# A change to a kernel

A Trainium2 kernel in raw Bass. Each change is traced through the code before it is run; then its result is given, and at the end why.

## The inputs

From the reference program:

~~~python
D_MODEL = 1024
BATCH = 1
SEQ = 256
DEPTH = 1
CHUNK = 64
CONV_CH = D_MODEL
CONV_K = 31
D_INNER = 2 * D_MODEL
HEAD_DIM = 64
N_HEADS = D_INNER // HEAD_DIM
N_GROUPS = 8
HEADS_PER_GROUP = N_HEADS // N_GROUPS
D_STATE = 128
SSM_CONV_K = 4
XBC_CH = D_INNER + 2 * N_GROUPS * D_STATE
FFN_HIDDEN = ((8 * D_MODEL // 3 + 255) // 256) * 256
RMS_EPS = 1e-6
LN_EPS = 1e-5
OFF_Z = 2 * CONV_CH
OFF_XBC = OFF_Z + D_INNER
OFF_DT = OFF_XBC + XBC_CH
OFF_GATE = OFF_DT + N_HEADS
IN_COLS = OFF_GATE + 2 * D_MODEL
LRU_HEADS = 16
LRU_HEAD_DIM = 64
D_LRU = LRU_HEADS * LRU_HEAD_DIM
SC_GROUPS = 8
SC_GROUP_DIM = 64
D_SC = SC_GROUPS * SC_GROUP_DIM
D_MIX = D_LRU + D_SC
D_IN = 2 * D_LRU + 3 * D_SC
LRU_CONV_WIDTH = 4
SC_CONV_WIDTH = 3
RG_C = 8.0
D_FF = 3 * D_MODEL
FFN_CONV_WIDTH = 3
EPS = 1e-6
_drawn_inputs = setup_inputs
def setup_inputs(seed=0):
    out = dict(first_inputs(seed))
    for name, value in second_inputs(seed + 1).items():
        if name != "x":
            out[name + "_2"] = value
    return out
def setup_inputs(seed=0):
    import zlib
    import numpy as np
    out = dict(_drawn_inputs(seed))
    spreads = {}
    factors = {'gate_b': 8.0,
     'glu_b': 4.783,
     'conv_ln_b': 5.726,
     'conv_pw_b': 3.452,
     'ssm_conv_b': 2.689,
     'norm1_g_2': 5.926,
     'lru_conv_b_2': 27.568,
     'lru_ba_2': 64.0,
     'lru_bx_2': 64.0,
     'norm2_g_2': 46.376,
     'final_g_2': 7.493}
    for name, (base, spread) in spreads.items():
        noise = np.random.default_rng([zlib.crc32(name.encode()), seed]).standard_normal(out[name].shape)
        drawn = base * np.exp(spread * noise) if base else spread * noise
        out[name] = jnp.asarray(drawn.astype(out[name].dtype))
    for name, factor in factors.items():
        out[name] = (out[name] * factor).astype(out[name].dtype)
    return out
~~~

## The kernel

This version passes the check below. Parts that the changes do not touch are left out, as marked.

~~~python
from contextlib import ExitStack
import numpy as np
import concourse.bass as bass
from concourse import mybir
F32 = mybir.dt.float32
F32R = mybir.dt.float32r
ALU = mybir.AluOpType
ACT = mybir.ActivationFunctionType
P = 128
T = 256
D = 1024
KD = D // P
TT = T // P
PIECE = 8 * P
RING = 8
LEAD = 6
# ... lines 17 to 19 left out
CONV_K = 31
PAD = CONV_K - 1
GROUPS = 8
HEADS = 32
HPG = HEADS // GROUPS
HD = 64
D_INNER = 2 * D
SSM_K = 4
# ... lines 28 to 36 left out
FFN_K = 3
# ... lines 38 to 40 left out
GLU0 = 0
SSM0 = GLU0 + 2 * KD
# ... lines 43 to 52 left out
UP1 = MIX0 + KD
DOWN1 = UP1 + 2 * KF
LRUX0 = DOWN1 + KF
SC0 = LRUX0 + KD
LRUG0 = SC0 + 3 * KSC
OUT2 = LRUG0 + KD
# ... lines 59 to 65 stand in the diff
DOWN1_REST = KF - 2 * KD
PARAMS = [("mix_pre_g", KD), ("glu_b", 2 * KD), ("conv_dw_w", KD * CONV_K), ("conv_dw_b", KD),
          ("conv_ln_g", KD), ("conv_ln_b", KD), ("conv_pw_b", KD), ("ssm_conv_w", 32 * SSM_K),
          ("ssm_conv_b", 32), ("d_skip", 16), ("ssm_norm_g", 16), ("gate_b", 2 * KD), ("mix_post_g", KD),
          ("ffn_pre_g", KD), ("ffn_post_g", KD), ("norm1_g_2", KD), ("lru_conv_w_2", KD * LRU_K),
          ("lru_conv_b_2", KD), ("lru_ba_2", KD), ("lru_bx_2", KD), ("lru_lambda_2", KD),
          ("sc_conv_w_2", KSC * SC_K), ("norm2_g_2", KD), ("ffn_conv_w_2", 2 * KF2 * FFN_K),
          ("final_g_2", KD), ("dt_bias", 1), ("a_log", 1)]
AT = {}
NPAR = 0
for _name, _n in PARAMS:
    AT[_name] = NPAR
# ... lines 78 to 102 left out
    return sum(q not in NATIVE for q in range(p)) + 1 + (6 if p < GATES0 else 8) * turn
STAGED_FFN1 = KD
class Count:
    def __init__(self, sem):
        self.sem, self.n, self.turn = sem, 0, None
    def value(self):
        return self.n if self.turn is None else self.n + self.per * self.turn
    def up(self, instruction):
        instruction.then_inc(self.sem, 1)
        self.n += 1
        return self.value()
    def enter(self, turn, per):
        self.turn, self.per, self.start = turn, per, self.n
# ... lines 116 to 118 left out
def hybrid_kernel(nc, x_in, weights, params_in, w_dt, lru_w, consts, out):
    cs_dram = nc.dram_tensor("cs_dram", [HEADS + HPG, T], F32).ap()
    stack = ExitStack()
    with stack:
        def sb(name, shape, dt=F32, scope=stack):
            return scope.enter_context(nc.sbuf_tensor(name, shape, dt))
        def sem(name):
            return stack.enter_context(nc.semaphore(name))
        raw = sb("raw", [P, RING, PIECE])
# ... lines 128 to 130 left out
        h_hi = sb("h_hi", [P, KD, T], F32R)
        h_lo = sb("h_lo", [P, KD, T], F32R)
        par = sb("par", [P, NPAR])
# ... lines 134 to 141 left out
        stage2 = sb("stage2", [P, 2, T])
        sp = sb("sp", [P, 8, KD])
        ident = cst[:, 0:P]
# ... lines 145 to 157 left out
        s3 = ExitStack()
        gates = sb("gates", [P, 2 * KD, T], scope=s3)
# ... lines 160 to 165 left out
        cbm = sb("cbm", [P, 3 * P], scope=s3)
        y = sb("y", [P, 2, T], scope=s3)
        ysq = sb("ysq", [P, 2, T], scope=s3)
        yn = sb("yn", [P, 2, T], scope=s3)
        mixed = sb("mixed", [P, KD, T], scope=s3)
        hf = mixed
# ... lines 172 to 177 stand in the diff
        hid_lo = sb("hid_lo", [P, KF2, T], F32R, s4)
        stage3 = sb("stage3", [P, 2, T], scope=s4)
        s4.close()
        s5 = ExitStack()
        ig = sb("ig", [P, KD, T], scope=s5)
        a_t = sb("a_t", [P, KD, T], scope=s5)
# ... lines 184 to 193 left out
        rs, rs2 = mean[:, :], sq_sum[:, 1, :]
        A = [stack.enter_context(nc.psum_tensor(f"A{i}", [P, 512], F32)) for i in range(4)]
        B = stack.enter_context(nc.psum_tensor("B", [P, 4, 512], F32))
# ... lines 197 to 214 left out
        up1_sums, up1_rstd = B[:, 3, 0:TT], B[:, 3, T:2 * T]
# ... lines 216 to 220 left out
        def block_bank(c):
            return A[1 + c % 2]
        def sc_bank(n):
            return SC_BANKS[n % 6]
        loaded = [sem(f"loaded{i}") for i in range(RING)]
        x_loaded = [sem("x_loaded0"), sem("x_loaded1")]
# ... lines 227 to 232 stand in the diff
        mean_ready, scale_ready, rstd_ready = sem("mean_ready"), sem("scale_ready"), sem("rstd_ready")
        staged, stage_hi, operand_ready = sem("staged"), sem("stage_hi"), sem("operand_ready")
        act_steps, dve_steps, pool_steps = sem("act_steps"), sem("dve_steps"), sem("pool_steps")
# ... lines 236 to 242 stand in the diff
        cb_ready, cb_used, xt_ready, xdt_ready = sem("cb_ready"), sem("cb_used"), sem("xt_ready"), sem("xdt_ready")
        dec_ready, m_ready, y_ready, yz_ready = sem("dec_ready"), sem("m_ready"), sem("y_ready"), sem("yz_ready")
        ysq_ready, first_tap = sem("ysq_ready"), sem("first_tap")
        conv_operand_ready, mixed_ready = sem("conv_operand_ready"), sem("mixed_ready")
        m_copied = sem("m_copied")
        conv_high, conv_low = sem("conv_high"), sem("conv_low")
        conv_sum_ready, centred, conv_norm, mix_drained = (
            sem("conv_sum_ready"), sem("centred"), sem("conv_norm"), sem("mix_drained"))
        x_new, lru_w_loaded, c_ready, sp_exp = sem("x_new"), sem("lru_w_loaded"), sem("c_ready"), sem("sp_exp")
        copied, xp_ready, bd_ready, bd_drained, a_ready, m2_ready, mult_ready, gelu_ready = (
            sem("copied"), sem("xp_ready"), sem("bd_ready"), sem("bd_drained"), sem("a_ready"), sem("m2_ready"),
            sem("mult_ready"), sem("gelu_ready"))
        sc_copied, tap_ready, conv2_ready = sem("sc_copied"), sem("tap_ready"), sem("conv2_ready")
        lru_tap, sc_ready, lru_ready = sem("lru_tap"), sem("sc_ready"), sem("lru_ready")
        sc_x_used = sem("sc_x_used")
        out_ready, stored = sem("out_ready"), sem("stored")
        output_done = sem("output_done")
        weighted, pool_out = sem("weighted"), sem("pool_out")
        last_scale = sem("last_scale")
        def col(name, c, n=1):
            return par[:, AT[name] + c:AT[name] + c + n]
        def dcol(name, c):
            return par[:, bass.ds(c + AT[name], 1)]
        block = stack.enter_context(nc.Block())
        @block.sync
        def _(sp_):
# ... lines 269 to 275 stand in the diff
                        sp_.wait_ge(pieces_done, p - RING + 1)
                    else:
                        sp_.wait_ge(lo_ready, split_order(p - RING))
                sp_.dma_start(raw[:, s, :], weights[src // 2, :, src % 2, :]).then_inc(loaded[s], 16)
                if p == 1:
                    sp_.dma_start(cst[:, :], consts).then_inc(const_loaded, 16)
                    sp_.dma_start(wdt[:, :, :], w_dt).then_inc(wdt_loaded, 16)
                    sp_.dma_start(par[:, EARLY_PAR:], params_in[:, EARLY_PAR:]).then_inc(par_loaded, 16)
            for c in range(0, DVE_OUT, 2):
                sp_.wait_ge(out_ready, c // 2 + 1)
                sp_.dma_start(out[:, c:c + 2, :], m_wide[:, c:c + 2, :]).then_inc(stored, 16)
            sp_.wait_ge(stored, 16 * (DVE_OUT // 2 + KD - DVE_OUT))
        @block.gpsimd
        def _(pool):
            nc.gpsimd.memset(half[:, :], -0.5).then_inc(constants_written, 1)
# ... lines 291 to 301 stand in the diff
                pool.wait_ge(weighted, c + 1)
                nc.gpsimd.tensor_tensor(m_wide[:, c, :], m_wide[:, c, :], rs, ALU.mult).then_inc(pool_out, 1)
        @block.tensor
        def _(pe):
            mm = nc.tensor.matmul
# ... lines 307 to 312 left out
            def native_loaded(p, turn=0):
                pe.wait_ge(loaded[p % RING], 16 * (p // RING + 1) + 16 * turn)
            def native_piece(p, dst, operand, ready=None):
                native_loaded(p)
                for k in range(KD):
                    if ready is not None:
                        pe.wait_ge(ready, k + 1)
                    ins = mm(dst, raw[:, p % RING, k * P:(k + 1) * P], operand[:, k, :], start=k == 0, stop=k == KD - 1)
                ins.then_inc(pieces_done, 1)
            def chunk_piece(p, turn, dst, hi, lo, operand=None):
                pe.wait_ge(lo_ready, split_order(p, turn))
                for k in range(KD):
                    if operand is not None:
                        pe.wait_ge(operand_ready, operand + k + 1)
                    ins = tile(p % RING, k, hi[:, k, :], lo[:, k, :], dst, k == 0, k == KD - 1)
                ins.then_inc(pieces_done, 1)
# ... lines 329 to 332 left out
            def two_pieces(p, bank0, bank1, hi, lo, ready, n):
                pe.wait_ge(lo_ready, split_order(p + 1))
                for k in range(KD):
                    pe.wait_ge(ready, n + k + 1)
                    for j, bank in enumerate((bank0, bank1)):
                        ins = tile((p + j) % RING, k, hi[:, k, :], lo[:, k, :], bank, k == 0, k == KD - 1)
                        if k == KD - 1:
                            ins.then_inc(pieces_done, 1)
# ... lines 341 to 356 left out
            def scaled_four(p, operand, summed_n, norm_n, banks, norm_bank):
                pe.wait_ge(lo_ready, split_order(p + 3))
                for k in range(KD):
                    pe.wait_ge(operand_ready, operand + k + 1)
                    for j in range(4):
                        ins = tile((p + j) % RING, k, h_hi[:, k, :], h_lo[:, k, :], banks[j], k == 0, k == KD - 1)
                        if k == KD - 1:
                            ins.then_inc(pieces_done, 1)
# ... lines 365 to 373 left out
            def spread_scale(n, bank=A[3]):
                pe.wait_ge(scale_ready, n)
                for t in range(TT):
                    ins = mm(bank[:, T + t * P:T + (t + 1) * P], scale[:, t:t + 1].to_broadcast([P, P]), ident, start=True,
                             stop=True)
                ins.then_inc(rstd_ready, 1)
            def stay_clocked(bank, n):
                for _ in range(n):
# ... lines 382 to 390 stand in the diff
                    pe.wait_ge(const_loaded, 16)
                    summed_squares(1, B[:, 3, :])
                if k == 5:
                    spread_scale(1, B[:, 3, :])
                ins = mm(A[1][:, 0:T], raw[:, GLU0 + 1, k * P:(k + 1) * P], gained_x[:, k, :], start=k == 0,
                         stop=k == KD - 1)
# ... lines 397 to 413 stand in the diff
                dtw = gates
                for n, src in enumerate([dtw[0:HEADS, 0, 0:P], dtw[0:HEADS, 0, P:T], dtw[0:HEADS, 1, 0:P],
                                         dtw[0:HEADS, 1, P:T], dtw[0:HEADS, 2, 0:P]]):
                    ins = nc.tensor.transpose(A[3][:, n * HEADS:(n + 1) * HEADS], src, ident[0:HEADS, 0:HEADS])
                ins.then_inc(tok_psum, 1)
            def ring_bank(o):
                return A[o % 3][:, 0:T]
            def single(p, o, turn=0, g=0):
                if o >= 3:
                    pe.wait_ge(drained, o - 2 + 6 * g)
                else:
                    pe.wait_ge(pairs_drained, KD - 1 if o < 2 else KD)
                chunk_piece(p, turn, ring_bank(o), h_hi, h_lo)
            for o in range(6):
                single(SSM0 + o, o)
                if o == 1:
                    step_transposes()
                    pe.wait_ge(dt_raw_used, 1)
                    pe.wait_ge(constants_written, 4)
                    clear_accumulators()
            def cb(g):
                pe.wait_ge(silu_ready, 4 * g + 2)
                pe.wait_ge(scale_read, g + 1)
                mm(A[3][:, 0:T], gb[:, 0, 0:P], gb[:, 1, :], start=True, stop=True)
                mm(A[3][:, T:T + P], gb[:, 0, P:T], gb[:, 1, P:T], start=True, stop=True).then_inc(cb_ready, 1)
# ... lines 439 to 446 left out
            def y_products(g):
                pe.wait_ge(m_ready, g + 1)
                for r in range(HPG):
                    rows = slice(HD * (r % 2), HD * (r % 2) + HD)
                    at = (r // 2) * T
# ... lines 452 to 463 left out
            def out_piece(p, turn, g, c):
                native_loaded(p, turn)
                pe.wait_ge(scale_read, g + 2)
# ... lines 467 to 469 left out
                ins.then_inc(pieces_done, 1)
# ... lines 471 to 600 left out
            for n in range(KSC * KD):
# ... lines 602 to 609 left out
                if n % 8 == 7:
                    ins.then_inc(pieces_done, 1)
            for m in range(KD):
# ... lines 613 to 620 left out
                ins.then_inc(pieces_done, 1)
# ... lines 622 to 629 left out
            with pe.Fori(1, UP2_TURNS) as i:
                for j in range(4):
                    pe.wait_ge(pairs_drained, i * 4 + (KD + j - 3))
                    up2_pair(j, i)
            pe.wait_ge(pairs_drained, KD + KF2 - 2)
            clear_accumulators()
            down_turns(DOWN2, 2, ops + KD)
            for m in range(KD):
# ... lines 638 to 646 left out
                ins.then_inc(pieces_done, 1)
# ... lines 648 to 650 left out
            ins.then_inc(rstd_ready, 1)
        @block.scalar
        def _(act):
            F = nc.scalar.activation
            own = Count(act_steps)
            def split_hi(p, turn=0):
                if p >= PIECES or p in NATIVE:
                    return
                s = p % RING
                act.wait_ge(loaded[s], 16 * (p // RING + 1) + 16 * turn)
                if p >= RING:
                    act.wait_ge(pieces_done, p + 1 - RING + 8 * turn)
                F(w_hi[:, s, :], raw[:, s, :], ACT.Copy).then_inc(hi_ready, 1)
            def split_stage(n, dst, turn=0, per=0):
                act.wait_ge(staged, n + 1 + per * turn)
                F(dst, stage[:, n % 2, :], ACT.Copy).then_inc(stage_hi, 1)
            act.dma_start(par[:, 0:EARLY_PAR], params_in[:, 0:EARLY_PAR]).then_inc(gain_loaded, 16)
# ... lines 668 to 697 stand in the diff
                    F(dtw[0:HEADS, 6, 0:1], par[0:HEADS, AT["a_log"]:AT["a_log"] + 1], ACT.Exp).then_inc(dt_exp, 1)
                if c == 6:
                    act.wait_ge(cs_ready, 1)
                    act.dma_start(cs_dram[0:HEADS, :], dtw[0:HEADS, 1, :]).then_inc(cs_stored, 16)
                    act.dma_start(cs_dram[HEADS:, :], dtw[0:HPG, 1, :]).then_inc(cs_stored, 16)
            act.wait_ge(cs_stored, 32)
            def load_csrow(g):
                at = slice(g * HPG, (g + 1) * HPG) if isinstance(g, int) else bass.ds(g * HPG, HPG)
                src = cs_dram[at, :]
                act.dma_start(csrow[:, :, :], src.partition_broadcast(P)).then_inc(csrow_loaded, 16)
            def drain_input(s, o, p, turn):
                act.wait_ge(pieces_done, p + 1 + 8 * turn)
                if s < 4:
                    F(ubuf[:, s, SSM_K - 1:], ring(o), ACT.Copy).then_inc(drained, 1)
                else:
                    F(zs[:, s - 4, :], ring(o), ACT.Silu).then_inc(drained, 1)
            def ring(o):
                return A[o % 3][:, 0:T]
            def first_taps(g):
                act.wait_ge(drained, drained_by(g, 3))
                dyn = not isinstance(g, int)
                for j in range(4):
                    at = (g * 4 + j) * SSM_K + SSM_K - 1
                    w = dcol("ssm_conv_w", at) if dyn else col("ssm_conv_w", at)
                    b = dcol("ssm_conv_b", g * 4 + j) if dyn else col("ssm_conv_b", g * 4 + j)
# ... lines 723 to 733 stand in the diff
                    F(gb[:, j, :], gb[:, j, :], ACT.Silu).then_inc(silu_ready, 1)
            def silu_x(g):
                for j in (2, 3):
                    act.wait_ge(conv_ready, 4 * g + (j + 1))
                    F(gb[:, j, :], gb[:, j, :], ACT.Silu).then_inc(silu_ready, 1)
            def exponents(g):
                act.wait_ge(csrow_loaded, 16 * g + 16)
                for b, (k, cols) in enumerate(((2, slice(0, P)), (4, slice(P, T)), (3, slice(P, T)))):
                    for r_ in range(HPG):
                        h = g * HPG + r_
                        cs = tok[:, k, h:h + 1] if isinstance(g, int) else tok[:, k, bass.ds(h, 1)]
                        n = own.up(F(dec[:, r_, b * P:(b + 1) * P], csrow[:, r_, cols], ACT.Relu, bias=cs, scale=-1.0))
                act.wait_ge(act_steps, n)
                load_csrow(g + 1)
            def decays(g):
                F(dec[:, :, :], dec[:, :, :], ACT.Exp, scale=-1.0).then_inc(dec_ready, 1)
# ... lines 750 to 756 stand in the diff
                split(1)
                split(2)
                silu_bc(g)
                drain_input(0, 0, base + IN_AT[0], t)
                split(3)
                drain_input(1, 1, base + IN_AT[1], t)
                silu_x(g)
                decays(g)
                drain_input(2, 2, base + IN_AT[2], t)
                split(5)
                drain_input(3, 3, base + IN_AT[3], t)
# ... lines 768 to 770 left out
                drain_input(4, 4, base + IN_AT[4], t)
                split(7)
                exponents(g + 1)
                drain_input(5, 5, base + IN_AT[5], t)
            def drain_gate(s, n, p, function=ACT.Identity):
# ... lines 776 to 782 stand in the diff
                for n in range(6 + EARLY):
                    p = TURN0 + n
                    if n == 1:
                        decays(0)
                    if n == 6:
# ... lines 788 to 791 left out
                    else:
                        drain_input(TURN_IN.index(n), n, p, 0)
# ... lines 794 to 806 left out
            def conv_operand(c):
                act.wait_ge(conv_norm, c + 1)
                F(acc[:, c, :], acc[:, c, :], ACT.Silu, bias=col("conv_ln_b", c)).then_inc(conv_operand_ready, 1)
                act.wait_ge(conv_operand_ready, c + 1)
                F(conv_hi[:, c, :], acc[:, c, :], ACT.Copy).then_inc(conv_high, 1)
            for n in range(2 * KD - EARLY):
                p = GATES0 + GATE_AT[n]
                drain_gate(EARLY + n, EARLY + n, p, ACT.Sigmoid if EARLY + n >= KD else ACT.Identity)
# ... lines 815 to 819 left out
                if n == 4:
                    y_squares(g)
                    act.wait_ge(drained, 6 * GROUPS + KD)
                    F(gates[:, 0:KD, :], gates[:, 0:KD, :], ACT.Sigmoid).then_inc(gates_ready, 1)
# ... lines 824 to 831 left out
            def mixed_high(m):
                act.wait_ge(mixed_ready, m + 1)
                F(h_hi[:, m, :], mixed[:, m, :], ACT.Copy).then_inc(stage_hi, 1)
# ... lines 835 to 840 left out
            def copy_and_square(src, dst_copy, dst_square):
                F(dst_square, src, ACT.Square).then_inc(squares_ready, 1)
                F(dst_copy, src, ACT.Copy).then_inc(m_copied, 1)
            for m in range(KD):
                split_hi(MIX0 + m + LEAD)
                act.wait_ge(pieces_done, MIX0 + m + 1)
# ... lines 847 to 895 left out
            def lru_first_tap(c):
                act.wait_ge(copied, c + 1)
                F(xp[:, c, 0:T], u2[:, c % 2, LRU_K - 1:], ACT.Identity, scale=col("lru_conv_w_2", c * LRU_K + LRU_K - 1),
                  bias=col("lru_conv_b_2", c)).then_inc(lru_tap, 1)
# ... lines 900 to 939 left out
            def hid2_high(n, b):
                act.wait_ge(staged, n + (staged_n + 1))
                at = slice(n, n + 1) if isinstance(n, int) else bass.ds(n, 1)
# ... lines 943 to 946 left out
            def ffn2_pair(j, i, first=False):
# ... lines 948 to 950 left out
                for half_ in range(2):
# ... lines 952 to 954 left out
                    at = n * (2 * FFN_K) + (half_ * FFN_K + 2)
# ... lines 956 to 973 left out
            for c in range(KD):
                act.wait_ge(x_new, 3 * KD + c + 1)
                F(sq_wide[:, c, 0:T], x[:, c, :], ACT.Square).then_inc(squares_ready, 1)
                F(m_wide[:, c, :], x[:, c, :], ACT.Identity, scale=col("final_g_2", c)).then_inc(weighted, 1)
            act.wait_ge(rstd_ready, 17)
            F(rs, pool_rstd, ACT.Copy).then_inc(last_scale, 1)
# ... lines 980 to 983 left out
        def _(dve):
            V = nc.vector
            own = Count(dve_steps)
            def after(value):
                dve.wait_ge(dve_steps, value)
            def split_lo(p, turn=0):
                if p >= PIECES or p in NATIVE:
                    return
                s = p % RING
                dve.wait_ge(hi_ready, split_order(p, turn))
                V.tensor_tensor(w_lo[:, s, :], raw[:, s, :], w_hi[:, s, :].bitcast(F32), ALU.subtract).then_inc(lo_ready, 1)
            def operand_low(n, src, hi, lo):
                dve.wait_ge(stage_hi, n + 1)
                V.tensor_tensor(lo, src, hi.bitcast(F32), ALU.subtract).then_inc(operand_ready, 1)
# ... lines 998 to 1000 left out
            def taps(c, ks, bias=None, start=None):
                dyn = not isinstance(c, int)
                def vs(k):
                    if dyn:
                        return v[:, bass.ds(c, 1), k:k + T].rearrange("p a t -> p (a t)")
                    return v[:, c, k:k + T]
                def w(k):
                    return dcol("conv_dw_w", c * CONV_K + k) if dyn else col("conv_dw_w", c * CONV_K + k)
                parts = (part[:, 0], part[:, 1])
                last = [None, None] if start else [own.value()] * 2
                for n, k in enumerate(ks):
                    dst = parts[n % 2]
                    if n == 0 and start == "sum":
                        ins = V.scalar_tensor_tensor(dst, vs(k), w(k), sum_of(c), ALU.mult, ALU.add)
                    elif n < 2 and start:
                        b = bias if n == 0 else None
                        ins = V.tensor_scalar(dst, vs(k), w(k), b, ALU.mult,
                                              ALU.add if b is not None else ALU.bypass)
                    else:
                        after(last[n % 2])
                        ins = V.scalar_tensor_tensor(dst, vs(k), w(k), dst, ALU.mult, ALU.add)
                    last[n % 2] = own.up(ins)
                after(last[(len(ks) - 1) % 2])
                return own.value()
            def sum_of(c):
                return acc[:, bass.ds(c, 1), :].rearrange("p a t -> p (a t)") if not isinstance(c, int) else acc[:, c, :]
            def add_parts(c):
                own.up(V.tensor_tensor(sum_of(c), part[:, 0], part[:, 1], ALU.add))
            square_sum_at = [None, None]
            def add_square(src, n0, c):
# ... lines 1031 to 1036 left out
                square_sum_at[b] = own.up(V.tensor_tensor(sq_sum[:, b, :], src[:, c, 0:T],
                                                          src[:, b, 0:T] if c < 4 else sq_sum[:, b, :], ALU.add))
            def add_squares_up():
                after(square_sum_at[1])
                V.tensor_tensor(sq_sum[:, 0, :], sq_sum[:, 0, :], sq_sum[:, 1, :], ALU.add).then_inc(squares_summed, 1)
            def sum_squares(src, n0):
# ... lines 1043 to 1049 stand in the diff
                V.tensor_scalar(v[:, c, PAD:], x[:, c, :], col("mix_pre_g", c), None, ALU.mult).then_inc(gained, 1)
            sum_squares(acc, 0)
            moment_of(1, D, RMS_EPS, up1_sums).then_inc(mean_ready, 1)
            dve.wait_ge(rstd_ready, 1)
# ... lines 1054 to 1067 stand in the diff
                after(own.up(V.tensor_tensor(t3, e, t2, ALU.mult)))
                own.up(V.tensor_scalar(t1, t3, 2.0, None, ALU.mult))
                after(own.up(V.tensor_tensor(t4, t3, t3, ALU.mult)))
                after(own.up(V.tensor_scalar(t2, t4, 1.0 / 15, None, ALU.mult)))
            def log1p_powers(t2, t4, ds):
                for d in ds:
                    after(own.up(V.scalar_tensor_tensor(t2, t2, 1.0 / d, t4, ALU.add, ALU.mult)))
            def log1p_last(t1, t2, dst):
# ... lines 1076 to 1089 stand in the diff
                if part_n == 2:
                    log1p_powers(dw[11], dw[13], (13, 11, 9, 7, 5, 3))
                if part_n == 3:
                    log1p_last(dw[10], dw[11], dw[14])
                    after(own.up(V.scalar_tensor_tensor(dw[0], dw[3], 0.0, dw[14], ALU.max, ALU.add)))
                    dve.wait_ge(dt_exp, 2)
                    after(own.up(V.tensor_scalar(dw[15], dw[0], dw[6][:, 0:1], -1.0, ALU.mult, ALU.mult)))
                    for t in range(TT):
                        own.up(V.tensor_tensor_scan(dw[1][:, t * P:(t + 1) * P], dw[8][:, 0:P],
                                                    dw[15][:, t * P:(t + 1) * P], 0.0, ALU.mult, ALU.add))
                    after(own.value())
# ... lines 1101 to 1123 stand in the diff
                    at = (g * 4 + j) * SSM_K + k
                    return dcol("ssm_conv_w", at) if dyn else col("ssm_conv_w", at)
                last = {}
                for k in range(SSM_K - 1):
                    for j in js:
                        src = ubuf[:, j, k:k + T]
# ... lines 1130 to 1141 left out
            def masked_scores(g):
                dve.wait_ge(cb_ready, g + 1)
                V.tensor_tensor(cbm[:, :], A[3][:, 0:3 * P], mask, ALU.mult).then_inc(cb_used, 1)
# ... lines 1145 to 1167 left out
            def y_normed(g, read=None):
                dyn = not isinstance(g, int)
                dve.wait_ge(rstd_ready, g + 2)
                if read is not None:
                    dve.wait_ge(pieces_done, read)
# ... lines 1173 to 1177 left out
                ins.then_inc(scale_read, 1)
# ... lines 1179 to 1186 left out
            def group_turn(g, los, read=None, turn=0, more=True, first=True):
                los = list(los)
                def lo(n=1):
                    for _ in range(n):
                        if los:
                            split_lo(los.pop(0), turn)
                if first:
                    conv_inputs(g, (0, 1))
# ... lines 1195 to 1227 stand in the diff
                lo()
                y_normed(g, read)
                lo(len(los))
# ... lines 1231 to 1240 stand in the diff
            conv_inputs(0, (2, 3))
            for n in range(4, 6):
                split_lo(SSM0 + n + LEAD)
            def ahead(base, count):
# ... lines 1245 to 1251 stand in the diff
            group_turn(g, ahead(GATES0, 8), GATES0 + OUT_AT[1] + 1, more=False)
            for n in range(8, GATE_AT[-1] + 1 - LEAD):
                split_lo(GATES0 + n + LEAD)
            after(own.value())
            last = [None, None]
# ... lines 1257 to 1275 left out
            dve.wait_ge(rstd_ready, 10)
# ... lines 1277 to 1285 left out
            dve.wait_ge(pieces_done, PW0)
# ... lines 1287 to 1290 left out
            for m in range(KD + 2):
                if m < KD:
                    dve.wait_ge(pieces_done, PW0 + m + 1)
# ... lines 1294 to 1296 left out
                    V.scalar_tensor_tensor(stage2[:, m % 2, :], A[(64 + m) % 3][:, 0:T], col("conv_pw_b", m),
                                           gates[:, m, :], ALU.add, ALU.mult).then_inc(mix_drained, 1)
                if 1 <= m <= KD:
                    after(own.value() - (m < KD))
                    dve.wait_ge(mix_drained, m)
                    V.tensor_tensor(mixed[:, m - 1, :], stage[:, (m - 1) % 2, :], stage2[:, (m - 1) % 2, :],
                                    ALU.add).then_inc(mixed_ready, 1)
# ... lines 1304 to 1308 left out
            def residual_scaled(sums_n, norm_n, gain, next_gain, hi_n, copied_n, sums, rstd):
                moment_of(sums_n, D, RMS_EPS, sums).then_inc(mean_ready, 1)
                dve.wait_ge(rstd_ready, norm_n)
# ... lines 1312 to 1378 left out
            with dve.Fori(1, UP1_TURNS) as i:
                own.enter(i - 1, 4)
                for j in range(4):
                    at = bass.ds(i * 4 + j, 1)
# ... lines 1383 to 1521 left out
            def hid2_low(n, b):
                dve.wait_ge(stage_hi, n + (hi_n + 1))
                at = slice(n, n + 1) if isinstance(n, int) else bass.ds(n, 1)
# ... lines 1525 to 1527 left out
            def ffn2_pair(j, i, first=False):
# ... lines 1529 to 1532 left out
                for k, half_ in ((1, 0), (1, 1), (0, 0), (0, 1)):
# ... lines 1534 to 1538 left out
                    at = n * (2 * FFN_K) + (half_ * FFN_K + k)
# ... lines 1540 to 1627 left out
def pack_params(a):
    def cols(v):
        return v.reshape(-1, P).T
    def taps(w):
        return w.reshape(w.shape[0], -1, P).transpose(2, 1, 0).reshape(P, -1)
# ... lines 1633 to 1647 left out
def kernel(**inputs):
# ... lines 1649 to 1651 left out
    at = 2 * D + D_INNER + 2 * D_INNER
# ... lines 1653 to 1675 left out
~~~

## The check

Each version is built for the chip and then run in the instruction-level simulator with its race detector on. The run must end, and the outputs must be finite and agree with the reference within bounds. A version can fail by a data race, a semaphore race, a deadlock, NaN or inf, wrong values, a read of memory that it has not written, or a refusal by the build. The simulator fills memory that was never written with NaN and refuses most reads of bytes that still belong to an earlier tile. The race detector takes semaphore waits and drains, with what follows from them, as order. Queue order serves between TensorE's matmuls and transposes, except in the row-tile case below; on another engine it does not order a compute instruction's write after an earlier compute instruction's read, whatever the distance. It also counts as data races, when nothing orders them, two engines on one PSUM bank and 32-partition quadrant, reads included; two matmuls from different row tiles of one tiling mode into one bank and quadrant; and two Pool instructions in which different Q7 cores both read or both write the same 16 partitions, the cores being counted from each operand's start partition. A wait on an engine's compute instruction covers its earlier compute instructions. Most reads of SBUF or PSUM bytes last written under another tensor's name are refused, padding included.

## Change 1, to the kernel above

~~~diff
--- before.py
+++ after.py
@@ -59,7 +59,7 @@
 UP2 = OUT2 + KD + KSC
 DOWN2 = UP2 + 2 * KF2
 PIECES = DOWN2 + KF2
-GLU_NATIVE = (0, 1, 2, 5, 9)
+GLU_NATIVE = (0, 1, 2, 3, 9)
 NATIVE = frozenset(GLU_NATIVE) | frozenset([LOOP0 + 8 * i + n for i in range(GROUPS - 1) for n in OUT_AT]) | frozenset(range(TAIL0, PW0)) | frozenset(range(OUT2, OUT2 + KSC))
 UP1_TURNS = 2 * KF // RING
 UP2_TURNS = 2 * KF2 // RING
@@ -172,6 +172,8 @@
         part = sb("part", [P, 2, T], scope=s3)
         wdt = sb("wdt", [P, KD, HEADS], scope=s3)
         tok = sb("tok", [P, 5, HEADS], scope=s3)
+        stack_of = sb("stack_of", [P, HEADS], scope=s3)
+        dt_parts = ysq[:, 0, :]
         s3.close()
         s4 = ExitStack()
         hid_hi = sb("hid_hi", [P, KF2, T], F32R, s4)
@@ -227,6 +229,7 @@
         const_loaded, wdt_loaded = sem("const_loaded"), sem("wdt_loaded")
         gain_loaded, gained, first_scaled = sem("gain_loaded"), sem("gained"), sem("first_scaled")
         par_loaded, first_scale = sem("par_loaded"), sem("first_scale")
+        first_half = sem("first_half")
         hi_ready, lo_ready, pieces_done = sem("hi_ready"), sem("lo_ready"), sem("pieces_done")
         constants_written = sem("constants_written")
         squares_ready, sums_ready, squares_summed = sem("squares_ready"), sem("sums_ready"), sem("squares_summed")
@@ -236,7 +239,8 @@
         dt_raw_ready, dt_raw_used, cs_ready, tok_psum, scale_read = (
             sem("dt_raw_ready"), sem("dt_raw_used"), sem("cs_ready"), sem("tok_psum"), sem("scale_read"))
         gates_ready, rs_ready, rs2_ready, scaled = sem("gates_ready"), sem("rs_ready"), sem("rs2_ready"), sem("scaled")
-        dt_abs, dt_exp = sem("dt_abs"), sem("dt_exp")
+        dt_parts_ready, dt_scaled, stack_ready, dt_exp = (
+            sem("dt_parts_ready"), sem("dt_scaled"), sem("stack_ready"), sem("dt_exp"))
         cs_stored, csrow_loaded = sem("cs_stored"), sem("csrow_loaded")
         gate_ready, pairs_drained, drained = sem("gate_ready"), sem("pairs_drained"), sem("drained")
         conv_ready, silu_ready = sem("conv_ready"), sem("silu_ready")
@@ -269,7 +273,13 @@
             for half_x in range(2):
                 ks = slice(half_x * KD // 2, (half_x + 1) * KD // 2)
                 sp_.dma_start(x[:, ks, :], x_in[:, ks, :]).then_inc(x_loaded[half_x], 16)
+            for half_w in range(2):
+                at = slice(half_w * PIECE // 2, (half_w + 1) * PIECE // 2)
+                sp_.dma_start(raw[:, 0, at], weights[0, :, 0, at]).then_inc(first_half if half_w == 0 else loaded[0], 16)
             for p, src in enumerate(stream_order()):
+                if p == 0:
+                    assert src == 0
+                    continue
                 s = p % RING
                 if p >= RING:
                     if p - RING in NATIVE:
@@ -291,11 +301,19 @@
             nc.gpsimd.memset(zero[:, :].bitcast(F32), 0.0).then_inc(constants_written, 1)
             nc.gpsimd.memset(v[:, :, 0:PAD], 0.0).then_inc(constants_written, 1)
             nc.gpsimd.memset(ubuf[:, :, 0:SSM_K - 1], 0.0).then_inc(constants_written, 1)
-            pool.wait_ge(constants_written, 4)
+            nc.gpsimd.memset(gates[0:HEADS, 8, :], 1.0).then_inc(constants_written, 1)
+            pool.wait_ge(constants_written, 5)
             def rsqrt(n):
                 pool.wait_ge(mean_ready, n)
                 nc.gpsimd.tensor_tensor(scale[:, :], moment[:, :], half[:, :], ALU.pow).then_inc(scale_ready, 1)
-            for n in range(1, 17):
+            rsqrt(1)
+            pool.wait_ge(const_loaded, 16)
+            nc.gpsimd.tensor_tensor(stack_of[:, :], ident[:, 0:HEADS], ident[:, HEADS:2 * HEADS], ALU.add).then_inc(pool_steps, 1)
+            for q in range(2, 4):
+                pool.wait_ge(pool_steps, q - 1)
+                nc.gpsimd.tensor_tensor(stack_of[:, :], stack_of[:, :], ident[:, q * HEADS:(q + 1) * HEADS],
+                                        ALU.add).then_inc(pool_steps if q == 2 else stack_ready, 1)
+            for n in range(2, 17):
                 rsqrt(n)
             pool.wait_ge(last_scale, 1)
             for c in range(DVE_OUT, KD):
@@ -382,9 +400,15 @@
                     mm(bank, zero[:, :], zero[:, :].unsqueeze(1).to_broadcast([P, 4, P]), start=True, stop=True,
                        skip_group_check=True)
             pe.wait_ge(constants_written, 4)
-            stay_clocked(A[2][:, :], 14)
+            stay_clocked(A[2][:, :], 12)
             gained_x = v[:, :, PAD:]
-            native_piece(GLU0, A[0][:, 0:T], gained_x, gained)
+            pe.wait_ge(first_half, 16)
+            for k in range(KD):
+                if k == KD // 2:
+                    native_loaded(GLU0)
+                pe.wait_ge(gained, k + 1)
+                ins = mm(A[0][:, 0:T], raw[:, GLU0, k * P:(k + 1) * P], gained_x[:, k, :], start=k == 0, stop=k == KD - 1)
+            ins.then_inc(pieces_done, 1)
             native_loaded(GLU0 + 1)
             for k in range(KD):
                 if k == 1:
@@ -397,17 +421,22 @@
             ins.then_inc(pieces_done, 1)
             pe.wait_ge(wdt_loaded, 16)
             for k in range(KD):
-                ins = mm(B[0:HEADS, 0, 0:T], wdt[:, k, :], gained_x[:, k, :], start=k == 0, stop=k == KD - 1)
-            ins.then_inc(dt_raw_ready, 1)
+                q = k % 4
+                ins = mm(B[q * HEADS:(q + 1) * HEADS, 0, 0:T], wdt[:, k, :], gained_x[:, k, :], start=k < 4, stop=k >= 4)
+            ins.then_inc(dt_parts_ready, 1)
             for c in range(1, KD):
                 for j in range(2):
                     if c >= 2:
                         pe.wait_ge(pairs_drained, c - 1)
                     p, dst = GLU0 + 2 * c + j, A[2 * (c % 2) + j][:, 0:T]
                     if p in NATIVE:
-                        native_piece(p, dst, hf, staged if j == 0 else None)
+                        native_piece(p, dst, hf, staged if p == GLU0 + 2 else None)
                     else:
-                        chunk_piece(p, 0, dst, h_hi, h_lo, 0 if p == GLU0 + 3 else None)
+                        chunk_piece(p, 0, dst, h_hi, h_lo, 0 if p == GLU0 + 4 else None)
+                    if p == GLU0 + 5:
+                        pe.wait_ge(stack_ready, 1)
+                        pe.wait_ge(dt_scaled, 1)
+                        mm(B[0:HEADS, 1, 0:T], stack_of[:, :], dt_parts, start=True, stop=True).then_inc(dt_raw_ready, 1)
             def step_transposes():
                 pe.wait_ge(cs_ready, 1)
                 pe.wait_ge(pairs_drained, KD)
@@ -668,30 +697,34 @@
             for c in range(KD):
                 act.wait_ge(x_loaded[c // (KD // 2)], 16)
                 F(acc[:, c, :], x[:, c, :], ACT.Square).then_inc(squares_ready, 1)
-            split_hi(GLU0 + 3)
+            act.wait_ge(rstd_ready, 1)
+            F(rs, up1_rstd, ACT.Copy).then_inc(first_scale, 1)
             for k in range(KD):
                 act.wait_ge(staged, k + 1)
                 F(h_hi[:, k, :], hf[:, k, :], ACT.Copy).then_inc(stage_hi, 1)
-            act.wait_ge(rstd_ready, 1)
-            F(rs, up1_rstd, ACT.Copy).then_inc(first_scale, 1)
             split_hi(GLU0 + 4)
             dtw = gates
             act.wait_ge(gain_loaded, 16)
             act.wait_ge(par_loaded, 16)
             for c in range(KD):
                 p = GLU0 + 2 * c
-                split_hi(p + LEAD)
                 if c == 0:
                     act.wait_ge(first_scaled, 1)
                 else:
+                    split_hi(p + LEAD - 1)
                     act.wait_ge(pieces_done, p + 1)
                 if c >= 2:
                     act.wait_ge(pairs_drained, c - 1)
                 F(stage2[:, c % 2, :], A[2 * (c % 2)][:, 0:T] if c else stage2[:, 0, :], ACT.Sigmoid,
                   bias=col("glu_b", KD + c)).then_inc(gate_ready, 1)
-                split_hi(p + 1 + LEAD)
+                if c == 0:
+                    split_hi(p + LEAD - 1)
+                split_hi(p + LEAD)
                 if c == 2:
-                    act.wait_ge(dt_abs, 1)
+                    act.wait_ge(dt_raw_ready, 1)
+                    F(dtw[0:HEADS, 3, :], B[0:HEADS, 1, 0:T], ACT.Identity,
+                      bias=par[0:HEADS, AT["dt_bias"]:AT["dt_bias"] + 1]).then_inc(dt_raw_used, 1)
+                    act.wait_ge(dt_raw_used, 1)
                     n = own.up(F(dtw[0:HEADS, 4, :], dtw[0:HEADS, 3, :], ACT.Abs))
                     act.wait_ge(act_steps, n)
                     F(dtw[0:HEADS, 5, :], dtw[0:HEADS, 4, :], ACT.Exp, scale=-1.0).then_inc(dt_exp, 1)
@@ -723,11 +756,7 @@
                     F(gb[:, j, :], ubuf[:, j, SSM_K - 1:], ACT.Identity, scale=w, bias=b).then_inc(first_tap, 1)
             load_csrow(0)
             act.wait_ge(constants_written, 4)
-            for s in range(6):
-                split_hi(SSM0 + s + LEAD)
-                drain_input(s, s, SSM0 + s, 0)
-                if s == 3:
-                    first_taps(0)
+            split_hi(SSM0 - 1 + LEAD)
             def silu_bc(g):
                 for j in (0, 1):
                     act.wait_ge(conv_ready, 4 * g + (j + 1))
@@ -750,7 +779,14 @@
             def y_squares(g):
                 act.wait_ge(yz_ready, g + 1)
                 F(ysq[:, :, :], y[:, :, :], ACT.Square).then_inc(ysq_ready, 1)
-            act.wait_ge(scale_read, 1)
+            for s in range(6):
+                split_hi(SSM0 + s + LEAD)
+                drain_input(s, s, SSM0 + s, 0)
+                if s == 2:
+                    act.wait_ge(scale_read, 1)
+                    exponents(0)
+                if s == 3:
+                    first_taps(0)
             def group_turn(g, base, t):
                 def split(n):
                     split_hi(base + n + LEAD, t)
@@ -776,7 +812,6 @@
                 act.wait_ge(pieces_done, p + 1)
                 F(gates[:, s, :], ring(n), function, bias=col("gate_b", s)).then_inc(drained, 1)
             def first_turn():
-                exponents(0)
                 split_hi(TURN0 + LEAD)
                 silu_bc(0)
                 silu_x(0)
@@ -1043,7 +1078,7 @@
                 for c in range(KD):
                     add_square(src, n0, c)
                 add_squares_up()
-            dve.wait_ge(constants_written, 4)
+            dve.wait_ge(constants_written, 5)
             dve.wait_ge(gain_loaded, 16)
             for c in range(KD):
                 dve.wait_ge(x_loaded[c // (KD // 2)], 16)
@@ -1054,14 +1089,29 @@
             for k in range(KD):
                 V.scalar_tensor_tensor(hf[:, k, :], x[:, k, :], col("mix_pre_g", k), up1_rstd, ALU.mult,
                                        ALU.mult).then_inc(staged, 1)
-            split_lo(GLU0 + 3)
-            for k in range(KD):
-                operand_low(k, hf[:, k, :], h_hi[:, k, :], h_lo[:, k, :])
             dve.wait_ge(first_scale, 1)
-            dve.wait_ge(dt_raw_ready, 1)
+            dve.wait_ge(dt_parts_ready, 1)
             V.tensor_tensor(stage2[:, 0, :], A[0][:, 0:T], rs, ALU.mult).then_inc(first_scaled, 1)
             first_value = own.up(V.tensor_tensor(v[:, 0, PAD:], A[1][:, 0:T], rs, ALU.mult))
+            V.tensor_tensor(dt_parts, B[:, 0, 0:T], rs, ALU.mult).then_inc(dt_scaled, 1)
+            for k in range(KD // 2):
+                operand_low(k, hf[:, k, :], h_hi[:, k, :], h_lo[:, k, :])
             split_lo(GLU0 + 4)
+            dve.wait_ge(const_loaded, 16)
+            dve.wait_ge(par_loaded, 16)
+            def glu_product(c):
+                p = GLU0 + 2 * c
+                dve.wait_ge(pieces_done, p + 2)
+                dve.wait_ge(gate_ready, c + 1)
+                if c == 0:
+                    after(first_value)
+                V.scalar_tensor_tensor(v[:, c, PAD:], A[2 * (c % 2) + 1][:, 0:T] if c else v[:, 0, PAD:], col("glu_b", c),
+                                       stage2[:, c % 2, :], ALU.add, ALU.mult).then_inc(pairs_drained, 1)
+            glu_product(0)
+            for k in range(KD // 2, KD):
+                operand_low(k, hf[:, k, :], h_hi[:, k, :], h_lo[:, k, :])
+            split_lo(GLU0 + 5)
+            split_lo(GLU0 + 6)
             def log1p_first(e, t1, t2, t3, t4):
                 after(own.up(V.tensor_scalar(t1, e, 2.0, None, ALU.add)))
                 after(own.up(V.reciprocal(t2, t1)))
@@ -1076,14 +1126,6 @@
                 after(own.up(V.scalar_tensor_tensor(dst, t2, 1.0, t1, ALU.add, ALU.mult)))
             dw = [gates[0:HEADS, j, :] for j in range(2 * KD)]
             def step_sizes(part_n):
-                if part_n == 0:
-                    dve.wait_ge(dt_raw_ready, 1)
-                    after(own.up(V.tensor_tensor(dw[4], B[0:HEADS, 0, 0:T], rs[0:HEADS, :], ALU.mult)))
-                    after(own.up(V.tensor_scalar(dw[3], dw[4],
-                                                 par[0:HEADS, AT["dt_bias"]:AT["dt_bias"] + 1], None, ALU.add)))
-                    V.tensor_copy(dw[7], dw[3]).then_inc(dt_abs, 1)
-                    own.up(V.memset(dw[8], 1.0))
-                    V.memset(dw[9], 0.0).then_inc(dt_raw_used, 1)
                 if part_n == 1:
                     dve.wait_ge(dt_exp, 1)
                     log1p_first(dw[5], dw[10], dw[11], dw[12], dw[13])
@@ -1101,23 +1143,20 @@
                     V.tensor_scalar(dw[2][:, 0:P], dw[1][:, 0:P], dw[1][:, P - 1:P], None,
                                     ALU.subtract).then_inc(cs_ready, 1)
             GLU_TAPS, LOOP_TAPS, LATE_TAPS = range(5), range(5, CONV_K - 4), range(CONV_K - 4, CONV_K)
-            dve.wait_ge(const_loaded, 16)
-            dve.wait_ge(par_loaded, 16)
-            for c in range(KD):
+            SHORT_TAPS, LONG_TAPS = range(3), range(3, CONV_K - 4)
+            def glu_taps(c):
+                dve.wait_ge(pairs_drained, c + 1)
+                taps(c, GLU_TAPS if c < 2 else SHORT_TAPS, col("conv_dw_b", c), start="bias")
+                add_parts(c)
+            for c in range(1, KD):
                 p = GLU0 + 2 * c
-                dve.wait_ge(pieces_done, p + 2)
-                dve.wait_ge(gate_ready, c + 1)
-                if c == 0:
-                    after(first_value)
-                V.scalar_tensor_tensor(v[:, c, PAD:], A[2 * (c % 2) + 1][:, 0:T] if c else v[:, 0, PAD:], col("glu_b", c),
-                                       stage2[:, c % 2, :], ALU.add, ALU.mult).then_inc(pairs_drained, 1)
-                dve.wait_ge(pairs_drained, c + 1)
+                glu_product(c)
+                split_lo(p + LEAD - 1)
+                glu_taps(c - 1)
                 split_lo(p + LEAD)
-                taps(c, GLU_TAPS, col("conv_dw_b", c), start="bias")
-                add_parts(c)
-                split_lo(p + 1 + LEAD)
-                if 1 <= c <= 4:
-                    step_sizes(c - 1)
+                if 3 <= c <= 5:
+                    step_sizes(c - 2)
+            glu_taps(KD - 1)
             def conv_inputs(g, js):
                 dyn = not isinstance(g, int)
                 def w(j, k):
@@ -1195,33 +1234,39 @@
                     lo()
                     conv_inputs(g, (2, 3))
                 lo()
+                looped = more and first
+                if looped:
+                    taps(g + 1, LONG_TAPS[:2], start="sum")
                 masked_scores(g)
+                turn_taps = LONG_TAPS[2:] if looped else LOOP_TAPS
                 if not first:
                     lo()
                     more_taps(0, LOOP_TAPS[12:])
                     add_parts(0)
                     after(own.value())
-                if more:
-                    taps(g + 1, LOOP_TAPS[:6], start="sum")
+                if looped:
+                    more_taps(g + 1, turn_taps[:6])
+                elif more:
+                    taps(g + 1, turn_taps[:6], start="sum")
                 else:
                     late_taps((0, 1))
                 x_by_dt(g)
                 decayed_scores(g)
                 lo()
                 if more:
-                    more_taps(g + 1, LOOP_TAPS[6:12])
+                    more_taps(g + 1, turn_taps[6:12])
                 else:
                     late_taps((2, 3))
                 y_gated(g)
                 lo(1 if first else 2)
                 if more:
-                    more_taps(g + 1, LOOP_TAPS[12:18])
+                    more_taps(g + 1, turn_taps[12:18])
                 else:
                     late_taps((4, 5))
                 lo()
                 y_mean(g)
                 if more:
-                    more_taps(g + 1, LOOP_TAPS[18:])
+                    more_taps(g + 1, turn_taps[18:])
                     add_parts(g + 1)
                 else:
                     late_taps((6, 7))
@@ -1231,10 +1276,11 @@
             def more_taps(c, ks):
                 taps(c, ks)
             after(own.value())
+            split_lo(SSM0 - 1 + LEAD)
+            dve.wait_ge(tok_psum, 1)
+            V.tensor_copy(tok[:, :, :], A[3][:, 0:5 * HEADS].rearrange("p (a b) -> p a b", a=5)).then_inc(scale_read, 1)
             for n in range(3):
                 split_lo(SSM0 + n + LEAD)
-            dve.wait_ge(tok_psum, 1)
-            V.tensor_copy(tok[:, :, :], A[3][:, 0:5 * HEADS].rearrange("p (a b) -> p a b", a=5)).then_inc(scale_read, 1)
             taps(0, LOOP_TAPS[:12], start="sum")
             conv_inputs(0, (0, 1))
             split_lo(SSM0 + 3 + LEAD)
@@ -1245,7 +1291,7 @@
                 return [base + n + LEAD for n in range(count) if base + n + LEAD not in NATIVE]
             group_turn(0, ahead(TURN0, 6 + EARLY), first=False)
             with dve.Fori(0, GROUPS - 2) as i:
-                own.enter(i, 4 * (SSM_K - 2) + len(LOOP_TAPS) + 1 + 2 + 1)
+                own.enter(i, 4 * (SSM_K - 2) + len(LONG_TAPS) + 1 + 2 + 1)
                 group_turn(i + 1, ahead(LOOP0, 8), i * 8 + (LOOP0 + OUT_AT[1] + 1), i)
                 own.leave(GROUPS - 2)
             g = GROUPS - 1
~~~

### Trace

Step 1. The hunks in order.
- GLU_NATIVE: native piece 5 becomes 3. This shifts split_order, hi_ready and lo_ready.
- New tile stack_of [128,32] in s3, 128 bytes per partition. dt_parts aliases ysq[:,0,:].
- New semaphores first_half, dt_parts_ready, dt_scaled and stack_ready. dt_abs goes.
- Sync: piece 0 is loaded in two halves.
- Pool: memset of gates row 8 (fifth constants_written), and three adds building stack_of.
- PE: 12 clocking matmuls. Piece 0 waits in two halves. The dt product goes to four quadrants of B bank 0, and a stacking matmul writes B bank 1.
- ACT: the rs copy moves before the h_hi copies. split_hi calls are re-timed. The bias add for dt moves here. exponents(0) moves into the SSM drains.
- DVE: dt_parts scaling, glu_product and glu_taps are split apart. Step part 0 is removed. LONG_TAPS and SHORT_TAPS appear. The tok copy moves earlier.

Step 2. Does the split sequence still match split_order? Natives among the first pieces are 0, 1, 2, 3, 9. So split_order gives 4→1, 5→2, 6→3, 7→4, 8→5, 10→6. ACT issues 4; at c=0 it issues 5, 6; at c=1 7, 8; at c=2 (9 skipped) 10; at c=7 19, 20; then `split_hi(SSM0 - 1 + LEAD)` gives 21, and the SSM loop starts at 22. DVE issues 4, 5, 6, then 7, 8 and so on to 19, 20, then 21, then 22. Both orders are ascending without gaps, so the counts agree.

Step 3. Can those waits cycle? split_hi(11) at c=3 needs pieces_done 4, which pieces 0 to 3 give. Piece 4 needs lo_ready 1 and operand_ready 1 to 8. The last four come after glu_product(0), which needs pieces_done 2 and gate_ready 1. That gate needs first_scaled. Piece 6 needs pairs_drained 2: glu_product(1) needs pieces_done 4 and gate_ready 2, and ACT's c=1 needs pieces_done 3. At c=7, split_hi(19) needs 12 pieces, and 21 needs 14. PE reaches each of these. No cycle is found.

Step 4. Piece 0 in halves: columns 0:512 raise first_half and 512:1024 raise loaded[0]. `pe.wait_ge(first_half, 16)` covers k=0..3, and native_loaded at k=4 covers the rest. The slot's next load (p=8) waits pieces_done 1, after both. loaded[0] still counts 16 for this piece. stream_order is not printed, but the added assert makes its first entry explicit.

Step 5. Is stack_of correct and ordered? The first add puts ident columns 0:32 plus 32:64. For q=2 the wait is pool_steps 1, and for q=3 it is 2, the value q=2 raised. All operands start at partition 0, so each core keeps to its own 16 partitions. Afterwards element (p,h) is 1 where p mod 32 = h. PE waits stack_ready 1, so all of it has been written under its own name.

Step 6. The dt product. k=0..3 start quadrants 0..3, and k=4..7 finish them. On trn2 the zero region is bank × written quadrants (the Trainium skill, PSUM — Partial Sum Buffer), so the four starts do not clear one another. All use the full 128 rows, so no differing row tiles arise. dt_parts_ready sits on the last matmul. DVE reads B[:,0] with all 128 partitions written. rs holds the same per-token value on each partition, so scaling before summing is equivalent. The stacked sum in B bank 1 waits dt_scaled, ACT waits dt_raw_ready, and clear_accumulators waits dt_raw_used. That chain closes bank reuse.

Step 7. Removed part 0. dw[3] is now written by ACT with the dt_bias bias. DVE reads it in part 3, after dt_exp. The value 1.0 in dw[8] comes from Pool, and `dve.wait_ge(constants_written, 5)` precedes the scan. dw[9] has no printed reader. PE and ACT waits at 4 are still met in order, since all five increments come from Pool.

Step 8. The moved rs copy. ACT now issues
`act.wait_ge(rstd_ready, 1)` and `F(rs, up1_rstd, ACT.Copy).then_inc(first_scale, 1)`
right after the eight squares. up1_rstd is `B[:, 3, T:2 * T]`, PSUM bank 3 of B on all four quadrants. Who else touches that bank then? DVE: `dve.wait_ge(rstd_ready, 1)`, then for k=0..7 `V.scalar_tensor_tensor(hf[:, k, :], x[:, k, :], col("mix_pre_g", k), up1_rstd, ...)`, each raising staged. That is eight DVE reads of the same bank.

Before the change, ACT waited staged 1 through 8 in the h_hi loop ahead of its copy, so it came after every DVE read. Now the staged waits follow the copy. Is there an order in the other direction? `dve.wait_ge(first_scale, 1)` stands after the hf loop, not before it. ACT's only new gate, rstd_ready 1, is the same event that releases DVE. Neither engine waits on the other between that event and its bank 3 reads.

Step 9. Could reads against reads be harmless? The PSUM page of the Trainium skill says ScalarE-read with VectorE-read on one bank × quadrant raises the collision, and the stated race detector counts reads too. Both operands cover partitions 0..127, so no quadrant split helps. The first DVE read and the ACT copy are both released by PE's spread_scale(1), so they are likely to coincide as well as unordered. This suspicion stands as a fault.

Step 10. Remaining places. With `looped`, taps 3..4 and then 5..26 run on channels 2 to 7, 24 in all. own.enter counts len(LONG_TAPS)=24 plus the same remainder. Channels 0 and 1 keep five GLU taps, and LOOP_TAPS serves them. exponents(0) waits scale_read 1, which the tok copy raises after tok_psum. tok_psum comes after piece 17 and needs neither piece 18's nor later drains. These hold.

Step 11. Weighing. The counts, the stacking matmul and the tap split trace cleanly. The unordered ACT and DVE reads of B bank 3 occur near the start of the run on every schedule, and no printed wait separates them. A builder objection to the four interleaved start groups in one bank cannot be settled from the page, but nothing printed supports it. The forecast is a data race, as a PSUM bank conflict between `F(rs, up1_rstd, ...)` and the hf products.

Verdict before the run: it fails with a data race (chance of passing: 4 in 100).

### Result

The version failed with a data race.

~~~text
PsumBankConflict: PSUM bank conflict (core 0): Activation READ(B) and the earlier DVE READ(B) both use PSUM bank 7, partitions 0-31, and nothing orders them: the earlier instruction is DVE instruction #24 and engine Activation is only synchronized with DVE instructions through #16.
Prior Instruction I-7332 : DVE TensorScalarPtr out=[dt.float32@mixed_set+1792:[[2048, 128], [1, 256]]] in=[dt.float32@x_set+1792:[[2048, 128], [1, 256]], dt.float32@par_set+7:[[782, 128], [1, 1]], dt.float32@B_set+1792:[[2048, 128], [1, 256]]] op0=AluOpType.mult reverse0=False op1=AluOpType.mult reverse1=False apply_transpose=False is_tensor_scalar_addr=False is_scalar_tensor_tensor=True is_tensor_tensor_scan=False negate_second_output=False  update:S[staged]++1
Current Instruction I-5724 : ACT Activation wait:S[rstd_ready]>=1 out=[dt.float32@mean_set:[[256, 128], [1, 256]]] in=[dt.float32@B_set+1792:[[2048, 128], [1, 256]], 0, 1, 0] func=ActivationFunctionType.Copy  update:S[first_scale]++1
~~~

## Trying a fix

Steps 8 and 9 found it: ACT's `F(rs, up1_rstd, ...)` and DVE's `hf` reads share PSUM bank 7, `B[:, 3]`. Waiting `first_scale` before the `hf` loop keeps ACT's early copy. Separately, `glu_taps(c)` rewrites `part` unordered after `add_parts(c - 1)` reads it; an `after` closes that.

~~~diff
--- before.py
+++ after.py
@@ -1087,8 +1087,8 @@
             moment_of(1, D, RMS_EPS, up1_sums).then_inc(mean_ready, 1)
             dve.wait_ge(rstd_ready, 1)
+            dve.wait_ge(first_scale, 1)
             for k in range(KD):
                 V.scalar_tensor_tensor(hf[:, k, :], x[:, k, :], col("mix_pre_g", k), up1_rstd, ALU.mult,
                                        ALU.mult).then_inc(staged, 1)
-            dve.wait_ge(first_scale, 1)
             dve.wait_ge(dt_parts_ready, 1)
             V.tensor_tensor(stage2[:, 0, :], A[0][:, 0:T], rs, ALU.mult).then_inc(first_scaled, 1)
@@ -1147,4 +1147,5 @@
             def glu_taps(c):
                 dve.wait_ge(pairs_drained, c + 1)
+                after(own.value())
                 taps(c, GLU_TAPS if c < 2 else SHORT_TAPS, col("conv_dw_b", c), start="bias")
                 add_parts(c)
~~~

ACT's copy needs only `rstd_ready` 1, so the moved wait orders its bank read before all eight DVE reads and closes no cycle. In `glu_taps`, `pairs_drained` at c + 1 names a product issued before `add_parts(c - 1)`; `after(own.value())` covers that read with increments already issued. Neither edit changes a count or a space total. The left-out turns and the re-timed `exponents(0)` remain the risk of a hidden second fault. Chance of passing: 82 in 100.

The patched version passed the check.

The run confirms that the two waits together suffice in the simulator; the patched version was not run on a chip. No run tested `glu_taps` alone. The patch cures the fault and keeps ACT's early copy, but the `hf` products can no longer start beside it. "`glu_taps(c)` rewrites `part` unordered" is too wide: the waits in `step_sizes` already cover c=3 to 5, which leaves c=1, 2, 6 and 7.

## Why change 1 failed

The Trainium skill's page "PSUM — Partial Sum Buffer" and the stated check decide the case: two engines on one bank and quadrant collide, reads included. Before the change, the eight `staged` waits stood ahead of ACT's copy and ordered it after every DVE product. A chip is at risk of harm: that page reports the error with status 1004 and mostly wrong data for colliding readers that overlap.

The trace in hindsight. The forecast was right. Step 8 decided it and step 9 gave the rule; the message confirms both.

Step 11 is false in "the tap split trace cleanly", and step 10 checked only tap counts. Formerly each channel's own product followed the previous `add_parts`, so its `pairs_drained` wait covered that read of `part`. Nothing printed replaced that order at `glu_taps(1)`. This second race is likely, but no run reported it; the patched version orders it in any case.

The passing run settles the doubt about the four interleaved start groups for the build and simulator only.

To carry over. When a PSUM access moves ahead of semaphore waits, list the other engines' accesses to the same bank and quadrant which those waits covered, reads included. When same-engine work is reordered, recheck which instruction each remaining wait covers.
